# A change to a kernel

A Trainium2 kernel in Tile. Each change is traced through the code before it is run; then its result is given, and at the end why.

## The inputs

From the reference program:

~~~python
D_MODEL = 1024
BATCH = 1
SEQ = 2048
DEPTH = 1
DEC_BATCH = 8
DEC_SEQ = 1
PAST_LEN = 16384
PAGE_SIZE = 128
MIX_WIDTH = D_MODEL
MLSTM_WIDTH = MIX_WIDTH // 2
POOL_WIDTH = MIX_WIDTH - MLSTM_WIDTH
N_HEADS = 4
HEAD_DIM = MLSTM_WIDTH // N_HEADS
POOL_WINDOWS = (2, 4, 8, 16)
N_POOL_GROUPS = len(POOL_WINDOWS)
POOL_GROUP_DIM = POOL_WIDTH // N_POOL_GROUPS
POOL_BUF = max(POOL_WINDOWS) - 1
D_FF = 4 * D_MODEL
CHUNK = 64
EPS = 1e-6
IN_COLS = 4 * MLSTM_WIDTH + 2 * N_HEADS + POOL_WIDTH
kernel_name = "hymba_mlstm_pool_adaln_step"
_drawn_inputs = setup_inputs
def setup_inputs(seed: int = 0) -> dict:
    key = jax.random.key(seed)
    ks = jax.random.split(key, 24)
    nrm = jax.random.normal
    f32 = jnp.float32
    d = {}
    d['x_prompt'] = nrm(ks[0], (BATCH, SEQ, D_MODEL), f32)
    d['x_sample'] = nrm(ks[1], (DEC_BATCH, DEC_SEQ, D_MODEL), f32)
    d['c_prompt'] = nrm(ks[2], (BATCH, D_MODEL), f32)
    d['c_sample'] = nrm(ks[3], (DEC_BATCH, D_MODEL), f32)
    d['state_C'] = nrm(ks[4], (DEPTH, DEC_BATCH, N_HEADS, HEAD_DIM, HEAD_DIM), f32) * HEAD_DIM ** -0.5
    d['state_n'] = nrm(ks[5], (DEPTH, DEC_BATCH, N_HEADS, HEAD_DIM), f32) * 0.5
    d['state_m'] = nrm(ks[6], (DEPTH, DEC_BATCH, N_HEADS), f32)
    d['state_pool'] = nrm(ks[7], (DEPTH, DEC_BATCH, POOL_BUF, POOL_WIDTH), f32)
    d['w_ada'] = nrm(ks[8], (DEPTH, D_MODEL, 6 * D_MODEL), f32) * D_MODEL ** -0.5
    d['b_ada'] = nrm(ks[9], (DEPTH, 6 * D_MODEL), f32) * 0.02
    d['g_pre1'] = 1.0 + 0.05 * nrm(ks[10], (DEPTH, D_MODEL), f32)
    d['g_post1'] = 1.0 + 0.05 * nrm(ks[11], (DEPTH, D_MODEL), f32)
    d['w_in'] = nrm(ks[12], (DEPTH, D_MODEL, IN_COLS), f32) * D_MODEL ** -0.5
    d['b_ig'] = 0.1 * nrm(ks[13], (DEPTH, N_HEADS), f32)
    d['b_fg'] = jnp.linspace(3.0, 6.0, N_HEADS, dtype=f32)[None, :] + 0.1 * nrm(ks[14], (DEPTH, N_HEADS), f32)
    d['g_head'] = 1.0 + 0.05 * nrm(ks[15], (DEPTH, HEAD_DIM), f32)
    d['w_pool'] = nrm(ks[16], (DEPTH, N_POOL_GROUPS, POOL_GROUP_DIM, POOL_GROUP_DIM), f32) * POOL_GROUP_DIM ** -0.5
    d['pool_scale'] = 0.5 + 0.1 * nrm(ks[17], (DEPTH, POOL_WIDTH), f32)
    d['w_out'] = nrm(ks[18], (DEPTH, MIX_WIDTH, D_MODEL), f32) * MIX_WIDTH ** -0.5
    d['g_pre2'] = 1.0 + 0.05 * nrm(ks[19], (DEPTH, D_MODEL), f32)
    d['g_post2'] = 1.0 + 0.05 * nrm(ks[20], (DEPTH, D_MODEL), f32)
    d['w_up'] = nrm(ks[21], (DEPTH, D_MODEL, D_FF), f32) * D_MODEL ** -0.5
    d['w_down'] = nrm(ks[22], (DEPTH, D_FF, D_MODEL), f32) * D_FF ** -0.5
    return d
def setup_inputs(seed=0):
    import zlib
    import numpy as np
    out = dict(_drawn_inputs(seed))
    spreads = {}
    factors = {'g_head': 2.814}
    for name, (base, spread) in spreads.items():
        noise = np.random.default_rng([zlib.crc32(name.encode()), seed]).standard_normal(out[name].shape)
        drawn = base * np.exp(spread * noise) if base else spread * noise
        out[name] = __import__('jax').numpy.asarray(drawn.astype(out[name].dtype))
    for name, factor in factors.items():
        out[name] = (out[name] * factor).astype(out[name].dtype)
    return out
~~~

## The kernel

This version passes the check below. Parts that the changes do not touch are left out, as marked.

~~~python
from contextlib import ExitStack
import concourse.bass as bass
import concourse.tile as tile
from concourse import mybir
from concourse._compat import with_exitstack
F32 = mybir.dt.float32
F32R = mybir.dt.float32r
BF16 = mybir.dt.bfloat16
I32 = mybir.dt.int32
AF = mybir.ActivationFunctionType
ALU = mybir.AluOpType
AX = mybir.AxisListType
PSUM = bass.MemoryType.PSUM
DRAM = bass.MemoryType.DRAM
P = 128
D = 1024
KT = D // P
H = 4
HD = 128
WM = H * HD
NS = 8
T = 512
NCH = T // P
TS = T + NS
UC = 256
# ... lines 26 to 29 left out
WARM_UP = 10
LOADED = 3
DFF = 4 * D
# ... lines 33 to 36 left out
        self.engine, self.tc, self.pinned = engine, tc, pinned
# ... lines 38 to 53 left out
):
# ... lines 55 to 58 left out
    S = x_prompt.shape[1]
    NB = S // T
# ... lines 61 to 64 left out
    w_ada_v = w_ada[0].rearrange("(k p) n -> p k n", p=P)
    w_in_v = w_in[0].rearrange("(k p) n -> p k n", p=P)
    w_out_v = w_out[0].rearrange("(k p) n -> p k n", p=P)
    w_up_v = w_up[0].rearrange("(k p) n -> p k n", p=P)
    w_down_v = w_down[0].rearrange("(k p) n -> p k n", p=P)
    const = ctx.enter_context(tc.tile_pool(name="const", bufs=1))
    acts = ctx.enter_context(tc.tile_pool(name="acts", bufs=3))
    wts = ctx.enter_context(tc.tile_pool(name="wts", bufs=4))
    rows = ctx.enter_context(tc.tile_pool(name="rows", bufs=2))
    small = ctx.enter_context(tc.tile_pool(name="small", bufs=3))
    dram = ctx.enter_context(tc.tile_pool(name="dram", bufs=1, space=DRAM))
# ... lines 76 to 78 left out
    def mm_bank():
        return bank("mm", 3)
    def tr_bank():
        return bank("tr", 2)
    def ml_bank():
        return bank("ml", 3)
    ident = const.tile([P, P], F32, name="ident")
# ... lines 86 to 92 left out
    def split(dst_hi, dst_lo, src, hi_eng=None):
        if hi_eng is None or hi_eng is act:
            act.copy(out=dst_hi, in_=src)
        else:
            hi_eng.tensor_copy(out=dst_hi, in_=src)
        dve.tensor_tensor(out=dst_lo, in0=src, in1=dst_hi.bitcast(F32), op=ALU.subtract)
    def fetch_unit(view):
        nk, n = view.shape[1:]
        raw = wts.tile([P, KT, UC], F32, name="raw", bufs=2)
        rv = raw.rearrange("p a b -> p (a b)")[:, :nk * n].rearrange("p (a b) -> p a b", b=n)
        sync.dma_start(out=rv, in_=view)
        return rv
    def split_unit(rv, gates=False):
        nk, n = rv.shape[1:]
        pieces = []
        m = 2 * UC // n
        for i in range(nk // m):
            hi = wts.tile([P, 2, UC + 8], F32R, name="whi", bufs=6)
            lo = wts.tile([P, 2, UC + 8], F32R, name="wlo", bufs=6)
# ... lines 112 to 114 left out
            split(hv[:, :, :n], lv[:, :, :n], rv[:, m * i:m * i + m, :])
            if gates:
                pool.tensor_copy(out=hv[:, :, n:], in_=gate_w[0][:, m * i:m * i + m])
                pool.tensor_copy(out=lv[:, :, n:], in_=gate_w[1][:, m * i:m * i + m])
            pieces += [(hv[:, kk], lv[:, kk]) for kk in range(m)]
        return pieces
    V0, O0, G0, U0 = 2 * WM, 3 * WM, 4 * WM, 4 * WM + 2 * H
    SH1, SC1, GA1, SH2, SC2, GA2 = (range(i * D // UC, (i + 1) * D // UC) for i in range(6))
    cols2 = [*SH2, *SC2]
    n_later = max(NB - 1, 1)
# ... lines 125 to 148 stand in the diff
                    yield next(up)
                for j in range(D // UC):
                    if b == 0:
                        yield cut(w_down_v[:, c * KT:(c + 1) * KT], 0, j)
                    else:
                        k0, hf = c * KT + j % 2 * 4, j // 2
                        yield w_down_v[:, k0:k0 + 4, hf * 512:(hf + 1) * 512]
    units_ahead, fetched = weight_units(), []
    def prefetch():
        unit = next(units_ahead, None)
        if unit is not None:
            fetched.append(fetch_unit(unit))
    def next_unit(gates=False):
        unit = split_unit(fetched.pop(0), gates)
        prefetch()
        return unit
    steps = []
    def tick():
        while steps:
            try:
                next(steps[0])
                return
            except StopIteration:
                steps.pop(0)
# ... lines 173 to 175 left out
    def proj(jobs, unit, xh, xl, w_stationary, order=None, ticks=0):
        order = order or (range(KT),)
        k_first, k_last = order[0][0], order[-1][-1]
        def step(out, a, b, j, k):
# ... lines 180 to 182 left out
            mh = xh[k // 4][:, k % 4, a:b]
            ml = xl[k // 4][:, k % 4, a:b]
# ... lines 185 to 200 left out
        for _ in range(3):
# ... lines 202 to 208 left out
    NM = NS + 1
    QP = 32
    NR = 3 * QP + NM + 1
    sel = const.tile([NR, NM], F32, name="sel")
# ... lines 213 to 224 left out
    sh_c = const.tile([P, 2, KT, NM], F32, name="sh_c")
    sc_c = const.tile([P, 2, KT, NM], F32, name="sc_c")
# ... lines 227 to 230 left out
    pscale = vcol[:, 16:20]
    def mod(raw, rt):
        mp = mm_bank()[:, :UC]
        for k0 in range(0, KT, 4):
# ... lines 235 to 237 left out
        act.copy(out=rt[:NR - 1], in_=mp[:NR - 1])
    def mod_load(u):
        raw = fetched.pop(0)
        rt = small.tile([NR, UC], F32, name="rt", bufs=2)
# ... lines 242 to 244 left out
    def cols_out(part, c0, rt):
# ... lines 246 to 250 left out
        k0 = c0 % D // P
# ... lines 252 to 257 left out
    def mod_cols(part, u):
        raw, rt = mod_load(u)
        return lambda: mod(raw, rt), lambda: cols_out(part, u * UC, rt)
    ga_sd = dram.tile([2, NS, D], F32, name="ga_sd")
    def mod_rows(part, u, g_post, ga_b):
        raw, rt = mod_load(u)
        c0 = u * UC % D
# ... lines 265 to 274 left out
    extras, late = [], []
# ... lines 276 to 285 left out
    def load_rows(src, p):
        xt = rows.tile([P, D], F32, name="xt", bufs=3)
        sync.dma_start(out=xt[:p], in_=src)
        return xt
    def scale_rows(xt, p, pin=False):
        junk = rows.tile([P, D], BF16, name="junk", bufs=1)
        ssq = small.tile([P, 1], F32, name="ssq")
# ... lines 293 to 303 left out
    def prenorm_steps(part, tiles, sample, xh, xl):
# ... lines 305 to 308 left out
        if sample is not None:
            tp = tr_bank()
# ... lines 311 to 318 left out
        for half in range(2):
            if half:
                xts = ahead + [scale_rows(load_rows(tiles[3], P), P, part == 0)]
                yield
                yield
            for k2 in range(KT // 2):
                tp = tr_bank().rearrange("p (k t) -> p k t", k=2)
                for kk in range(2):
                    k = 2 * k2 + kk
                    for i, xt in enumerate(xts):
                        pe.transpose(tp[:, kk, i * P:(i + 1) * P], xt[:, k * P:(k + 1) * P], ident)
                for kk in range(2):
                    k = 2 * k2 + kk
                    yt = rows.tile([P, TS // 2], F32, name="yt", bufs=2)[:, :2 * P]
                    act.activation(out=yt, in_=tp[:, kk], func=AF.Identity,
                                   scale=sc_c[:, part, k, 0:1], bias=sh_c[:, part, k, 0:1])
                    a = half * 2 * P
                    split(xh[k // 4][:, k % 4, a:a + 2 * P], xl[k // 4][:, k % 4, a:a + 2 * P], yt, hi_eng=dve)
                if half == 0 and k2 == 1:
                    ahead.append(scale_rows(load_rows(tiles[2], P), P, part == 0))
                yield
    def post_norm(halves, tmp, p, res, ga, dst):
        xt = rows.tile([P, D], F32, name="xt", bufs=3)
        sync.dma_start(out=xt[:p], in_=res)
        junk = rows.tile([P, D], BF16, name="junk", bufs=1)
        sq = small.tile([P, 2], F32, name="sq2", bufs=5)
        hw = D // 2
        for i, src in enumerate(halves):
            act.activation(out=junk[:p, i * hw:(i + 1) * hw], in_=src, func=AF.Square, accum_out=sq[:p, i:i + 1])
        ssq = small.tile([P, 1], F32, name="ssq")
        dve.tensor_tensor(out=ssq[:p], in0=sq[:p, 0:1], in1=sq[:p, 1:2], op=ALU.add)
        r = rsqrt_mean(ssq[:p], D, p, 1)
        for i, src in enumerate(halves):
            sl = slice(i * hw, (i + 1) * hw)
# ... lines 353 to 359 stand in the diff
        ssq = small.tile([P, 1], F32, name="ssq")
        dve.tensor_reduce(out=ssq[:p], in_=sq[:p], op=ALU.add, axis=AX.X)
        r = rsqrt_mean(ssq[:p], D, p, 1)
# ... lines 363 to 369 stand in the diff
        return [x1_d[b * T + i * P:b * T + (i + 1) * P] for i in range(NCH)]
    def y_tiles(b):
        return [y_d[b * T + i * P:b * T + (i + 1) * P] for i in range(NCH)]
    def spans(b):
        return [(0, TS // 2), (TS // 2, TS)] if b == 0 else [(0, T)]
    with tc.tile_pool(name="start", bufs=1) as sp0:
        c_t = sp0.tile([NM, D], F32, name="c_t")
        e_t = sp0.tile([P, KT, NM], F32, name="e_t")
        sync.dma_start(out=c_t[0:1], in_=c_prompt)
        sync.dma_start(out=c_t[1:NM], in_=c_sample)
        first = [u for i in range(D // UC) for u in (i, D // UC + i)]
        raws = {}
        def load_first(us):
            for u in us:
                raws[u] = sp0.tile([P, KT, UC], F32, name="raw0", bufs=6)
                sync.dma_start(out=raws[u], in_=w_ada_v[:, :, u * UC:(u + 1) * UC])
        xrows = [rows.tile([P, D], F32, name="xt", bufs=3) for _ in range(3)]
        xrows += [sp0.tile([P, D], F32, name=n) for n in ("x3", "xs")]
# ... lines 388 to 394 stand in the diff
        sync.dma_start(out=vec_in[8:16], in_=g_pre2[0].rearrange("(k p) -> k p", p=P))
        sync.dma_start(out=vec_in[16:20], in_=pool_scale[0].rearrange("(k p) -> k p", p=P))
# ... lines 397 to 415 stand in the diff
        cv = cps[:, :KT * NM].rearrange("p (k n) -> p k n", n=NM)
        cT = scT[:, :, :NM]
        act.activation(out=e_t, in_=cv, func=AF.Tanh, scale=0.5)
        dve.scalar_tensor_tensor(out=e_t, in0=e_t, scalar=1.0, in1=cv, op0=ALU.add, op1=ALU.mult)
        dve.tensor_scalar(out=cT, in0=e_t, scalar1=0.5, scalar2=None, op0=ALU.mult)
        vps = tr_bank()
        pe.transpose(vps[:, 0:24], vec_in, ident[:24, :24])
# ... lines 423 to 425 left out
        def square_first(tiles):
            ssq = small.tile([P, H], F32, name="hq")
            pool.memset(ssq, 1.0)
            for n, i in enumerate(tiles):
                p = P if i < NCH else NS
                junk = rows.tile([P, D], BF16, name="junk", bufs=1)
                act.activation(out=junk[:p], in_=xrows[i][:p], func=AF.Square, accum_out=ssq[:p, n:n + 1])
            return ssq
        def scale_first(tiles, ssq):
            r = rsqrt_mean(ssq, D, P, H)
            for n, i in enumerate(tiles):
                p = P if i < NCH else NS
                dve.tensor_scalar(out=xrows[i][:p], in0=xrows[i][:p], scalar1=r[:p, n:n + 1], scalar2=None,
                                  op0=ALU.mult)
# ... lines 440 to 446 stand in the diff
                act.copy(out=xT[:, 4 * hf:4 * hf + 4, i * P:i * P + p], in_=tp)
        xh0 = [acts.tile([P, 4, TS], F32R, name="hi4") for _ in range(2)]
        xl0 = [acts.tile([P, 4, TS], F32R, name="lo4") for _ in range(2)]
        def modulate(k):
# ... lines 451 to 462 stand in the diff
                a, p = (t * P, P) if t < NCH else (T, NS)
                for k in (2 * i, 2 * i + 1):
                    (wh, wl), mh, ml = unit[k % 2], *(x[k // 4][:, k % 4, a:a + p] for x in (xh0, xl0))
                    for n, (l, r) in enumerate([(mh, wh), (mh, wl), (ml, wh)]):
                        pe.matmul(out, lhsT=l, rhs=r, start=k == n == 0 and t % 2 == 0,
                                  stop=k == KT - 1 and n == 2 and (t % 2 == 1 or t == NCH))
        pairs = [(first[i], first[i + 1]) for i in range(0, len(first), 2)]
        def rt_of(u):
            return bias[:, u * UC:(u + 1) * UC]
        def cols(i, which):
            u = pairs[i][which]
            cols_out(0, u * UC, rt_of(u))
        pinned.append(True)
        early, rest = range(2), range(2, NCH + 1)
        v = [v_pair(i) for i in range(len(pairs))]
# ... lines 478 to 516 stand in the diff
        prefetch()
        prefetch()
        x_cur = (xh0, xl0)
    with tc.tile_pool(name="p1c", bufs=1) as p1c, tc.tile_pool(name="p1", bufs=1) as p1:
        selh = p1c.tile([36, H, P], F32R, name="selh")
        selh_f = p1.tile([36, H, P], F32, name="kw", bufs=2)
        pool.memset(selh_f, 0.0)
        for off in (0, 32):
# ... lines 525 to 527 left out
        e127 = p1c.tile([P, P], F32, name="e127")
# ... lines 529 to 531 left out
        ones8 = p1c.tile([NS, P], F32, name="ones8")
        pool.memset(ones8, 1.0)
        zrow = p1c.tile([H, P], F32, name="zrow")
        pool.memset(zrow, 0.0)
        pool.memset(selh_f, 0.0)
        rhls, quads = [], []
        for i in range(2):
            rhl = p1c.tile([36, P], F32R, name=f"rhl{i}")
            dve.tensor_copy(out=rhl, in_=selh_f[:, 0])
            rhls.append(rhl)
# ... lines 542 to 549 stand in the diff
            dve.tensor_scalar(out=icnt[:, g], in0=icnt[:, g], scalar1=float(w), scalar2=None, op0=ALU.min)
        dve.reciprocal(out=icnt, in_=icnt)
        msel = p1c.tile([NS * BUF, H, NS], F32, name="msel")
        pool.memset(msel, 1.0)
        for g, w in enumerate(WINDOWS):
            pool.affine_select(out=msel[:, g], in_=msel[:, g], pattern=[[-BUF, NS]], base=-(BUF + 1 - w),
                               channel_multiplier=1, compare_op=ALU.is_ge, fill=0.0)
            pool.affine_select(out=msel[:, g], in_=msel[:, g], pattern=[[BUF, NS]], base=BUF - 1,
                               channel_multiplier=-1, compare_op=ALU.is_ge, fill=0.0)
        C = p1c.tile([P, H, HD + 1], F32, name="C")
        pool.memset(C, 0.0)
        m_init = p1c.tile([H, 1], F32, name="m_init")
        pool.memset(m_init, 0.0)
        ucar = p1c.tile([P, H, BUF], F32, name="ucar")
        pool.memset(ucar, 0.0)
        vt = p1c.tile([P, NCH, H, HD + 1], F32, name="vt")
        pool.memset(vt[:, :, :, HD:], 1.0)
        vs = p1c.tile([NS, H, HD + 1], F32, name="vs")
        pool.memset(vs[:, :, HD:], 1.0)
        gs = p1c.tile([NS, 2 * H], F32, name="gs")
        ga_b = [p1c.tile([P, 512], F32, name=f"ga1b{i}") for i in range(2)]
        def logsig(out, x, p, shape):
            e = small.tile([P] + shape, F32, name="lse")[:p]
            dve.scalar_tensor_tensor(out=e, in0=x, scalar=-1.0, in1=x, op0=ALU.mult, op1=ALU.max)
            act.activation(out=e, in_=e, func=AF.Exp, scale=-1.0)
            act.activation(out=e, in_=e, func=AF.Ln, bias=one_t[:p])
            dve.scalar_tensor_tensor(out=out, in0=x, scalar=0.0, in1=e, op0=ALU.min, op1=ALU.subtract)
        def head_out(num, em, p, hv, junk):
            nd = small.tile([P, H], F32, name="nd")[:p]
            den = num[:, :, HD]
# ... lines 580 to 588 left out
        def head_mix(hv, p, sig, mh, ml, a):
            tp = tr_bank()[:, :H * p].rearrange("p (h t) -> p h t", h=H)
# ... lines 591 to 597 left out
        def sample_heads(q, k, hvs):
            sm = p1.tile([NS, H], F32, name="s_m")
            sync.dma_start(out=sm, in_=state_m[0])
            lf = small.tile([NS, H], F32, name="s_lf")
# ... lines 602 to 604 left out
            dve.tensor_tensor(out=g, in0=lf, in1=sm, op=ALU.add)
# ... lines 606 to 609 left out
            dve.tensor_tensor(out=w, in0=ig, in1=m, op=ALU.subtract)
            act.activation(out=w, in_=w, func=AF.Exp)
            a = p1.tile([NS, H], F32, name="s_a")
            dve.tensor_tensor(out=a, in0=g, in1=m, op=ALU.subtract)
            act.activation(out=a, in_=a, func=AF.Exp)
            em = p1.tile([NS, H], F32, name="s_em")
            act.activation(out=em, in_=m, func=AF.Exp, scale=-1.0)
            amask = p1.tile([NS, NS, H], F32, name="s_am")
            dve.tensor_tensor(out=amask, in0=a[:, None, :].broadcast_to([NS, NS, H]),
                              in1=ident[:NS, :NS, None].broadcast_to([NS, NS, H]), op=ALU.mult)
            bp = ml_bank()
            pe.matmul(bp[:, :NS * H], lhsT=ones8, rhs=amask.rearrange("p a b -> p (a b)"), start=True, stop=True)
            ab = p1.tile([P, NS, H], F32, name="s_ab")
            act.copy(out=ab, in_=bp[:, :NS * H].rearrange("p (a b) -> p a b", b=H))
            prod = p1.tile([P, H, NS], F32, name="s_prod")
            dve.tensor_tensor(out=prod, in0=q[:, :, T:], in1=k[:, :, T:], op=ALU.mult)
            sp = ml_bank()
            for h in range(H):
                pe.matmul(sp[:NS, h:h + 1], lhsT=prod[:, h], rhs=one_t, start=True, stop=True)
            s = p1.tile([NS, H], F32, name="s_s")
            dve.tensor_tensor(out=s, in0=sp[:NS, :H], in1=w, op=ALU.mult)
# ... lines 631 to 639 stand in the diff
                dve.tensor_copy(out=qm[:, b, :, b], in_=q[:, :, T + b])
            nt = p1.tile([NS * H, HD], F32, name="s_nt")
            sync.dma_start(out=nt, in_=state_n[0].rearrange("b h d -> (b h) d"))
            npz = tr_bank()
            pe.transpose(npz[:, :NS * H], nt, ident[:NS * H, :NS * H])
            nT = p1.tile([P, NS, H], F32, name="s_nT")
            dve.tensor_copy(out=nT, in_=npz[:, :NS * H].rearrange("p (a b) -> p a b", b=H))
# ... lines 647 to 698 stand in the diff
            act.copy(out=nts, in_=np2[:NS * H, :HD])
            sync.dma_start(out=n_sample[0].rearrange("b h d -> (b h) d"), in_=nts)
            hv = num[:, :, :HD]
            head_out(num, em, NS, hv, p1.tile([P, H, HD], F32, name="kw", bufs=2)[:NS])
            hvs.append(hv)
# ... lines 704 to 709 stand in the diff
            def v_out(j, vp, i, p):
                dst = vt[:, i] if i < NCH else vs
                act.copy(out=dst[:, 2 * j:2 * j + 2, :HD], in_=vp[:, :UC].rearrange("p (h d) -> p h d", h=2))
                if j == 1:
                    dst = gz[:, i] if i < NCH else gs
                    dve.tensor_tensor(out=dst, in0=vp[:, UC:], in1=bgate[:p], op=ALU.add)
            todo = [(i, P, i * P) for i in range(NCH)] + ([(NCH, NS, T)] if b == 0 else [])
            for j in range(2):
                if j == 0 and b == 0:
                    for vp, (i, p, _) in zip(v_first, todo):
# ... lines 720 to 723 left out
                n = UC + 2 * H if j == 1 else UC
                for grp in (todo[:2], todo[2:]):
                    vps = [mm_bank()[:p, :n] for _, p, _ in grp]
                    proj([(vp, a, a + p, None) for vp, (_, p, a) in zip(vps, grp)], unit, xh, xl, False,
                         None if j else (LOW, HIGH))
                    for vp, (i, p, _) in zip(vps, grp):
                        v_out(j, vp, i, p)
                finish()
            logsig(gz[:, :, H:], gz[:, :, H:], P, [NCH, H])
            q = p1.tile([P, H, TS], F32, name="q")
            k = p1.tile([P, H, TS], F32, name="k")
            def chunk_gates(c, m_init):
                rhl, quad = rhls[c % 2], quads[c % 2]
                gp = tr_bank()
                pe.transpose(gp[:H, 0:P], gz[:, c, H:], ident)
                pe.transpose(gp[:H, P:2 * P], gz[:, c, :H], ident)
                lf = p1.tile([H, 2, P], F32, name="lf", bufs=1)
                act.copy(out=lf, in_=gp[:H, :2 * P].rearrange("p (a t) -> p a t", a=2))
# ... lines 742 to 768 left out
            def chunk_weights(c):
# ... lines 770 to 777 left out
                wp = ml_bank().rearrange("p (h t) -> p h t", h=H)
# ... lines 779 to 791 left out
                kp = tr_bank().rearrange("p (h t) -> p h t", h=H)
                for h in range(H):
                    pe.transpose(kp[:, h], k[:, h, t0:t1], ident)
                kw = p1.tile([P, H, HD], F32, name="kw", bufs=2)
# ... lines 796 to 803 left out
            def chunk_heads(c, w, ae):
                t0, t1 = c * P, (c + 1) * P
                num = p1.tile([P, H, HD + 1], F32, name="num", bufs=2)
# ... lines 807 to 812 left out
                for g in range(2):
                    qc = ml_bank()[:, :2 * (HD + 1)].rearrange("p (h e) -> p h e", h=2)
# ... lines 815 to 823 left out
            def chunk_state(c, kw, al):
                for g in range(2):
                    up = ml_bank()[:, :2 * (HD + 1)].rearrange("p (h e) -> p h e", h=2)
# ... lines 827 to 870 left out
            def u_or_o(dst, off, func, scale, j0=0, j1=2):
                for j in range(j0, j1):
                    unit = next_unit()
                    finish = start_extra()
                    for jj in range(2):
                        for s0, s1 in sps:
                            mp = mm_bank()[:, :s1 - s0]
                            proj([(mp, s0, s1, jj)], unit, xh, xl, True, None, 1 if b == 0 and dst is uext else 2)
                            act.activation(out=dst[:, 2 * j + jj, off + s0:off + s1], in_=mp, func=func, scale=scale)
                    finish()
            u_or_o(uext, BUF, AF.Copy, 1.0)
            mh = [None, p1.tile([P, 4, TS], F32R, name="q")]
            ml = [None, p1.tile([P, 4, TS], F32R, name="k")]
# ... lines 884 to 887 left out
            def pool_sums(g):
# ... lines 889 to 891 left out
                while width < win:
                    nxt = p1.tile([P, nw], F32, name="ps_a" if width in (1, 4) else "ps_b")
                    lo = 2 * width - 1
                    dve.tensor_tensor(out=nxt[:, lo:], in0=cur[:, lo:], in1=cur[:, lo - width:nw - width], op=ALU.add)
                    cur = nxt
                    width *= 2
                pd = p1.tile([P, TS], F32, name="pd", bufs=2)
                u_now = uext[:, g, BUF:nw]
                dve.scalar_tensor_tensor(out=pd[:, :T], in0=cur[:, BUF:], scalar=1.0 / win, in1=u_now,
                                         op0=ALU.mult, op1=ALU.subtract)
                if b == 0:
                    dve.tensor_tensor(out=pd[:, :16], in0=cur[:, BUF:BUF + 16], in1=icnt[:, g], op=ALU.mult)
                    dve.tensor_tensor(out=pd[:, :16], in0=pd[:, :16], in1=u_now[:, :16], op=ALU.subtract)
                    sp = tr_bank()
                    pe.matmul(sp[:, :NS], lhsT=spool[:, g], rhs=msel[:, g], start=True, stop=True)
                    us = uext[:, g, nw:]
                    dve.tensor_tensor(out=pd[:, T:], in0=sp[:, :NS], in1=us, op=ALU.add)
# ... lines 909 to 929 stand in the diff
                up = tr_bank()
                for g in range(H):
                    pe.transpose(up[:BUF, g * P:(g + 1) * P], uext[:, g, T:T + BUF], ident)
                ur = p1.tile([P, H, P], F32, name="mx", bufs=1).rearrange("p a b -> p (a b)")[:BUF]
                act.copy(out=ur, in_=up[:BUF])
                sync.dma_start(out=pool_prompt[0, 0], in_=ur)
            if b == 0:
                up = tr_bank()
                for g in range(H):
                    pe.transpose(up[:NS, g * P:(g + 1) * P], uext[:, g, BUF + T:], ident)
                ur = p1.tile([P, H, P], F32, name="mx", bufs=1).rearrange("p a b -> p (a b)")[:BUF]
                act.copy(out=ur[:NS], in_=up[:NS])
# ... lines 942 to 944 left out
            mh[0] = acts.tile([P, 4, TS], F32R, name="hi4")
            ml[0] = acts.tile([P, 4, TS], F32R, name="lo4")
            m_init = m_last[0]
            if b < NB - 1:
                x_cur = prenorm(0, x_tiles(b + 1), None)
            else:
                x_cur = prenorm(1, x1_tiles(0), x1_d[S:]) if NB > 1 else None
            tick()
            for c in range(NCH):
                head_mix(hvs[c], P, sig, mh[0], ml[0], c * P)
            if b == 0:
                head_mix(hv_s[0], NS, sig, mh[0], ml[0], T)
            res = []
            for n, w in (("sig", TS), ("uext", BUF + TS)):
                rt = p1.tile([P, H, w], F32, name=n).rearrange("p a b -> p (a b)")
                res += [[rt[:, i * 512:(i + 1) * 512] for i in (0, 1)], [rt[:, i * 512:(i + 1) * 512] for i in (2, 3)]]
            todo = [(i, P, i * P) for i in range(NCH)]
            if b == 0:
                todo.append((NCH, NS, T))
                res.append([p1.tile([P, H, HD], F32, name="hv", bufs=4).rearrange("p a b -> p (a b)")[:NS]
# ... lines 965 to 996 left out
        act.copy(out=nf, in_=np3[:H, :HD])
# ... lines 998 to 1001 left out
    with tc.tile_pool(name="p2c", bufs=1) as p2c, tc.tile_pool(name="p2", bufs=1) as p2:
# ... lines 1003 to 1016 left out
        def finish_t(acc):
            for i in range(NCH + 1):
                p, a = (P, i * P) if i < NCH else (NS, T)
                halves = []
                for hf in range(2):
                    tp = tr_bank()
# ... lines 1023 to 1033 left out
        def down_rows(b, c, fh, fl, acc):
            last = c == DFF // CHUNK_FF - 1
            if last:
                res = []
                if b == NB - 1:
                    for n in ("hi4", "lo4"):
                        xr = acts.tile([P, 4, TS], F32R, name=n).rearrange("p a b -> p (a b)").bitcast(F32)
                        res += [xr[:, :D], xr[:, D:2 * D]]
                    for i in range(NCH):
                        sync.dma_start(out=res[i], in_=x1_tiles(b)[i])
            sqs = [small.tile([P, 2], F32, name="sq2", bufs=5) for _ in range(NCH)] if last else None
            for hf in range(2):
                mps = [ml_bank() for _ in range(3)] + [mm_bank()]
                for kk in range(2):
                    k0 = c * KT + 4 * kk
                    unit = next_unit()
                    for i in range(NCH):
                        mp, t0, t1 = mps[i], i * P, (i + 1) * P
                        for k in range(4):
                            (wh, wl), fhk, flk = unit[k], fh[kk][:, k, t0:t1], fl[kk][:, k, t0:t1]
                            for n, (l, r) in enumerate([(fhk, wh), (fhk, wl), (flk, wh)]):
# ... lines 1055 to 1059 left out
                        dst = acc[2 * i + hf][:, :512]
                        if c == 0:
                            act.copy(out=dst, in_=mp)
                        else:
                            dve.tensor_tensor(out=dst, in0=mp, in1=dst, op=ALU.add)
                        if last:
                            junk = rows.tile([P, D], BF16, name="junk", bufs=1)
                            act.activation(out=junk[:, :512], in_=dst, func=AF.Square, accum_out=sqs[i][:, hf:hf + 1])
# ... lines 1068 to 1074 stand in the diff
            acc = [p2.tile([P, TS], F32, name=f"acc{j}") for j in range(KT)]
            for c in range(DFF // CHUNK_FF):
                fh, fl = [], []
                for g in range(2):
                    fp = acts if (2 * c + g) % 4 == 0 else p2
                    fh.append(fp.tile([P, 4, TS], F32R, name="hi4", bufs=3))
                    fl.append(fp.tile([P, 4, TS], F32R, name="lo4", bufs=3))
                    for j in range(2):
                        f0 = c * CHUNK_FF + g * 512 + j * UC
                        unit = next_unit()
                        finish = start_extra()
                        todo = [(s0, s1, jj) for jj in range(2) for s0, s1 in sps]
                        n = 2 if f0 == 0 else 1
                        for i in range(0, len(todo), n):
                            jobs = [(mm_bank()[:, :s1 - s0], s0, s1, jj) for s0, s1, jj in todo[i:i + n]]
                            proj(jobs, unit, xh, xl, True, (LOW, HIGH) if f0 == 0 else None)
                            for mp, s0, s1, jj in jobs:
                                if b == 0 and f0 == 0:
                                    rt = ft = rows.tile([P, TS // 2], F32, name="yt", bufs=2)[:, :s1 - s0]
                                else:
                                    rt, ft = (p2.tile([P, T], F32, name=n, bufs=2)[:, :s1 - s0]
                                              for n in ("relu", "fsq"))
                                act.activation(out=rt, in_=mp, func=AF.Relu)
                                dve.tensor_tensor(out=ft, in0=rt, in1=rt, op=ALU.mult)
                                split(fh[g][:, 2 * j + jj, s0:s1], fl[g][:, 2 * j + jj, s0:s1], ft)
                        finish()
                if c == DFF // CHUNK_FF - 1 and b < NB - 1:
# ... lines 1102 to 1117 left out
def kernel(**inputs):
# ... lines 1119 to 1125 left out
    for name in _INS:
        a = _np.ascontiguousarray(inputs[name])
        arrays[f"in_{name}_dram"] = a
        args.append(nc.dram_tensor(f"in_{name}_dram", a.shape, _mybir.dt.from_np(a.dtype), kind="ExternalInput").ap())
    outs = _outs(inputs["x_prompt"].shape[1])
    for i, (shape, dtype) in enumerate(outs):
        dt = _mybir.dt.from_np(_np.dtype(dtype))
        args.append(nc.dram_tensor(f"out_{i}_dram", shape, dt, kind="ExternalOutput").ap())
# ... lines 1134 to 1137 left out
~~~

## The check

Each version is built for the chip and then run in the instruction-level simulator with its race detector on. The run must end, and the outputs must be finite and agree with the reference within bounds. A version can fail by a data race, a semaphore race, a deadlock, NaN or inf, wrong values, a read of memory that it has not written, or a refusal by the build. The simulator fills memory that was never written with NaN and refuses most reads of bytes that still belong to an earlier tile. Tile gives a tile its slot at its first write; tiles of one tag take their slots in the order in which the code first writes them, while other ready work may be reordered; a deadlock over slots is found when the kernel is built.

## Change 1, to the kernel above

~~~diff
--- before.py
+++ after.py
@@ -125,24 +125,31 @@
     ada1 = [[*GA1]] + [[] for _ in range(NB - 1)]
     for b in range(n_later):
         ada1[min(b + 1, NB - 1)] += cols2[b * len(cols2) // n_later:(b + 1) * len(cols2) // n_later]
+    folded_d = dram.tile([WM, D], F32, name="folded_d")
+    folded_v = folded_d.rearrange("(k p) n -> p k n", p=P)
     def weight_units():
         def cut(view, c0, j=0):
             return view[:, :, c0 + j * UC:c0 + (j + 1) * UC]
-        def beside(units, ada):
-            ada = list(ada)
+        def ada(u):
+            return cut(w_ada_v, u * UC)
+        def w_out_half(half, hf):
+            return w_out_v[:, 4 * half:4 * half + 4, hf * 512:(hf + 1) * 512]
+        def beside(units, others):
+            others = list(others)
             for unit in units:
                 yield unit
-                if ada:
-                    yield cut(w_ada_v, ada.pop(0) * UC)
+                if others:
+                    yield others.pop(0)
         for b in range(NB):
             yield from beside(
                 [cut(w_in_v, V0, j) for j in range(b == 0, 2)]
-                + [cut(w_in_v, c0, j) for c0 in (0, WM, U0, O0) for j in range(2)], ada1[b])
+                + [cut(w_in_v, c0, j) for c0 in (0, WM, U0, O0) for j in range(2)],
+                [ada(u) for u in ada1[b]] + [w_out_half(1, hf) for hf in range(2) if b == 0])
             for hf in range(2):
-                for k0 in (4, 0):
-                    yield w_out_v[:, k0:k0 + 4, hf * 512:(hf + 1) * 512]
+                yield folded_v[:, :, hf * 512:(hf + 1) * 512]
+                yield w_out_half(0, hf)
         for b in range(NB):
-            up = beside([cut(w_up_v, 0, j) for j in range(DFF // UC)], GA2 if b == 0 else ())
+            up = beside([cut(w_up_v, 0, j) for j in range(DFF // UC)], [ada(u) for u in GA2] if b == 0 else ())
             n_up = CHUNK_FF // UC
             for c in range(DFF // CHUNK_FF):
                 for _ in range(n_up + (len(GA2) if b == 0 and c == 0 else 0)):
@@ -353,7 +360,7 @@
             dve.scalar_tensor_tensor(out=tmp[i], in0=src, scalar=r, in1=ga[i][:p], op0=ALU.mult, op1=ALU.mult)
             pool.tensor_tensor(out=xt[:p, sl], in0=xt[:p, sl], in1=tmp[i], op=ALU.add)
         sync.dma_start(out=dst, in_=xt[:p])
-    def finish_norm(scaled, sq, p, x_src, dst, xt=None):
+    def finish_norm(scaled, sq, p, x_src, dst, xt=None, by_half=False):
         if xt is None:
             xt = rows.tile([P, D], F32, name="xt", bufs=3)
             sync.dma_start(out=xt[:p], in_=x_src)
@@ -363,7 +370,10 @@
         for hf, src in enumerate(scaled):
             xv = xt[:p, hf * 512:(hf + 1) * 512]
             dve.scalar_tensor_tensor(out=xv, in0=src, scalar=r, in1=xv, op0=ALU.mult, op1=ALU.add)
-        sync.dma_start(out=dst, in_=xt[:p])
+            if by_half:
+                sync.dma_start(out=dst[:, hf * 512:(hf + 1) * 512], in_=xv)
+        if not by_half:
+            sync.dma_start(out=dst, in_=xt[:p])
     def x_tiles(b):
         return [x_d[b * T + i * P:b * T + (i + 1) * P] for i in range(NCH)]
     def x1_tiles(b):
@@ -388,7 +398,8 @@
         def load_x(i):
             sync.dma_start(out=xrows[i][:P if i < NCH else NS], in_=x_tiles(0)[i] if i < NCH else xs_d)
         gate_f = sp0.tile([P, KT, 2 * H], F32, name="gate_f")
-        load_first(first[:1])
+        for i in range(NCH + 1):
+            load_x(i)
         vec_in = sp0.tile([24, P], F32, name="vec_in")
         pool.memset(vec_in, 0.0)
         sync.dma_start(out=vec_in[0:8], in_=g_pre1[0].rearrange("(k p) -> k p", p=P))
@@ -397,19 +408,18 @@
         sync.dma_start(out=vec_in[20:21], in_=g_head)
         bias = sp0.tile([NR, 2 * D], F32, name="bias")
         sync.dma_start(out=bias[NR - 1:], in_=b_ada[:, :2 * D])
-        load_x(0)
-        load_x(1)
-        load_first(first[1:2])
+        load_first(first[:4])
+        v_raw = fetch_unit(w_in_v[:, :, V0:V0 + UC])
+        load_first(first[4:6])
         sync.dma_start(out=bgate[:, 0:H], in_=b_ig.broadcast_to([P, H]))
         sync.dma_start(out=bgate[:, H:], in_=b_fg.broadcast_to([P, H]))
-        sync.dma_start(out=gate_f, in_=w_in_v[:, :, G0:U0])
-        for i in range(2, NCH + 1):
-            load_x(i)
-        load_first(first[2:6])
-        v_raw = fetch_unit(w_in_v[:, :, V0:V0 + UC])
-        wp = ml_bank()
-        for _ in range(WARM_UP):
-            pe.matmul(wp[:, :P], lhsT=ident, rhs=ident, start=True, stop=True)
+        wp = mm_bank()
+        v_banks = [ml_bank() for _ in range(3)]
+        v_first = [v_banks[i // 2][:, i % 2 * UC:(i % 2 + 1) * UC] for i in range(NCH)] + [v_banks[2][:NS, :UC]]
+        def warm_up(n):
+            for _ in range(n):
+                pe.matmul(wp[:, :P], lhsT=ident, rhs=ident, start=True, stop=True)
+        warm_up(WARM_UP)
         cps = tr_bank()
         for k in range(KT):
             pe.transpose(cps[:, k * NM:(k + 1) * NM], c_t[:, k * P:(k + 1) * P], ident[:NM, :NM])
@@ -440,7 +450,7 @@
         def transpose_first(i):
             p = P if i < NCH else NS
             for hf in range(2):
-                tp = ml_bank()[:, :4 * p].rearrange("p (k t) -> p k t", k=4)
+                tp = tr_bank()[:, :4 * p].rearrange("p (k t) -> p k t", k=4)
                 for kk in range(4):
                     k = 4 * hf + kk
                     pe.transpose(tp[:, kk], xrows[i][:p, k * P:(k + 1) * P], ident[:p, :p])
@@ -451,12 +461,13 @@
             y = xT[:, k, :T]
             act.activation(out=y, in_=y, func=AF.Identity, scale=sc_c[:, 0, k, 0:1], bias=sh_c[:, 0, k, 0:1])
             y = xT[:, k, T:]
-            dve.tensor_tensor(out=y, in0=y, in1=sc_c[:, 0, k, 1:NM], op=ALU.mult)
-            dve.tensor_tensor(out=y, in0=y, in1=sh_c[:, 0, k, 1:NM], op=ALU.add)
+            pool.tensor_tensor(out=y, in0=y, in1=sc_c[:, 0, k, 1:NM], op=ALU.mult)
+            pool.tensor_tensor(out=y, in0=y, in1=sh_c[:, 0, k, 1:NM], op=ALU.add)
             split(xh0[k // 4][:, k % 4], xl0[k // 4][:, k % 4], xT[:, k], hi_eng=dve)
         def v_pair(i):
             modulate(2 * i)
             modulate(2 * i + 1)
+            yield
             unit = split_unit(v_raw[:, 2 * i:2 * i + 2])
             yield
             for t, out in enumerate(v_first):
@@ -478,39 +489,45 @@
         def mods(i, which):
             u = pairs[i][which]
             mod(raws[u], rt_of(u))
-        scale_first(early, square_first(early))
-        mods(0, 0)
+        ssq = square_first(early)
+        scale_first(early, ssq)
         ssq = square_first(rest)
-        transpose_first(0)
-        load_first(first[6:])
-        mods(0, 1)
-        transpose_first(1)
+        for t in early:
+            transpose_first(t)
         scale_first(rest, ssq)
-        cols(0, 0)
-        mods(1, 0)
-        cols(0, 1)
         for t in rest:
             transpose_first(t)
-        v_banks = [ml_bank() for _ in range(3)]
-        v_first = [v_banks[i // 2][:, i % 2 * UC:(i % 2 + 1) * UC] for i in range(NCH)] + [v_banks[2][:NS, :UC]]
+        def mod_pair(i):
+            for which in range(2):
+                mods(i, which)
+            for which in range(2):
+                cols(i, which)
+        mod_pair(0)
+        load_first(first[6:])
+        sync.dma_start(out=gate_f, in_=w_in_v[:, :, G0:U0])
+        next(v[0], None)
+        mods(1, 0)
         mods(1, 1)
         cols(1, 0)
-        next(v[0])
+        cols(1, 1)
+        next(v[0], None)
+        next(v[1], None)
         mods(2, 0)
-        cols(1, 1)
+        next(v[0], None)
+        next(v[1], None)
         mods(2, 1)
-        next(v[1])
         cols(2, 0)
-        next(v[0], None)
         cols(2, 1)
+        next(v[1], None)
+        next(v[2], None)
+        next(v[2], None)
         mods(3, 0)
-        next(v[2])
         mods(3, 1)
         cols(3, 0)
-        next(v[1], None)
         cols(3, 1)
-        next(v[3])
         next(v[2], None)
+        next(v[3], None)
+        next(v[3], None)
         next(v[3], None)
         pinned.clear()
         split(*gate_w, gate_f)
@@ -542,8 +559,25 @@
             quad = p1c.tile([68, P], F32, name=f"quad{i}")
             pool.memset(quad, 0.0)
             quads.append(quad)
-        wpl = p1c.tile([P, H, P], F32, name="wpl")
+        wpl = p1.tile([P, H, HD], F32, name="kw", bufs=2)
         sync.dma_start(out=wpl, in_=w_pool[0].rearrange("g c d -> c g d"))
+        wp_t = p1c.tile([P, H, P], F32, name="wp_t")
+        wp_ps = tr_bank().rearrange("p (g c) -> p g c", g=H)
+        for g in range(H):
+            pe.transpose(wp_ps[:, g], wpl[:, g], ident)
+        for g in range(H):
+            act.activation(out=wp_t[:, g], in_=wp_ps[:, g], func=AF.Copy, scale=pscale[:, g:g + 1])
+        def fold(hf):
+            raw = fetched.pop(0)
+            prefetch()
+            def product():
+                for g in range(H):
+                    fp = mm_bank()
+                    pe.matmul(fp, lhsT=wp_t[:, g], rhs=raw[:, g], start=True, stop=True)
+                    act.copy(out=raw[:, g], in_=fp)
+            def store():
+                sync.dma_start(out=folded_v[:, :, hf * 512:(hf + 1) * 512], in_=raw)
+            return product, store
         icnt = p1c.tile([P, H, 16], F32, name="icnt")
         pool.iota(icnt, pattern=[[0, H], [1, 16]], base=1, channel_multiplier=0, allow_small_or_imprecise_dtypes=True)
         for g, w in enumerate(WINDOWS):
@@ -631,9 +665,16 @@
             kp = tr_bank()
             for h in range(H):
                 pe.transpose(kp[:NS, h * HD:(h + 1) * HD], k[:, h, T:], ident)
-            kw = p1.tile([P, H, HD], F32, name="kw", bufs=2)[:NS]
-            dve.tensor_tensor(out=kw, in0=kp[:NS].rearrange("p (h d) -> p h d", h=H),
-                              in1=w[:, :, None].broadcast_to([NS, H, HD]), op=ALU.mult)
+            quarters = [slice(h * QP, h * QP + NS) for h in range(H)]
+            kw = p1.tile([3 * QP + NS, HD], F32, name="s_kw")
+            pool.memset(kw, 0.0)
+            vq = p1.tile([3 * QP + NS, HD + 1], F32, name="s_vq")
+            aq = p1.tile([3 * QP + NS, 1], F32, name="s_aq")
+            for h, at in enumerate(quarters):
+                dve.tensor_scalar(out=kw[at], in0=kp[:NS, h * HD:(h + 1) * HD], scalar1=w[:, h:h + 1], scalar2=None,
+                                  op0=ALU.mult)
+                dve.tensor_copy(out=vq[at], in_=vs[:, h])
+                dve.tensor_copy(out=aq[at], in_=a[:, h:h + 1])
             qm = p1.tile([P, NS, H, NS], F32, name="s_qm")
             pool.memset(qm, 0.0)
             for b in range(NS):
@@ -647,52 +688,41 @@
             n1 = p1.tile([P, NS, H], F32, name="s_n1")
             num = p1.tile([P, H, HD + 1], F32, name="num", bufs=2)[:NS]
             yield
-            turns = [(g, b) for g in range(2) for b in range(NS)]
             room = [acts.tile([P, 4, TS], F32R, name=n) for n in ("hi4", "lo4")]
             slots = [t.rearrange("p a b -> p (a b)").bitcast(F32)[:, :16 * (HD + 1)]
                      .rearrange("p (s h e) -> p s h e", s=4, h=4)[:, i] for t in room for i in range(4)]
-            def load(i):
-                g, b = turns[2 * i]
-                for bb in range(2):
-                    sync.dma_start(out=slots[i][:, 2 * bb:2 * bb + 2, :HD],
-                                   in_=state_C[0, b + bb, 2 * g:2 * g + 2].rearrange("h d e -> d h e"))
-            for i in range(LOADED):
-                load(i)
-            def ready(g, b):
-                hs = slice(2 * g, 2 * g + 2)
-                n = turns.index((g, b))
-                if n % 2 == 0 and n // 2 + LOADED < len(slots):
-                    load(n // 2 + LOADED)
-                ct = slots[n // 2][:, 2 * (n % 2):2 * (n % 2) + 2]
-                dve.tensor_copy(out=ct[:, :, HD], in_=nT[:, b, hs])
-                km = small.tile([NR, UC], F32, name="rt", bufs=2)[:NS].rearrange("p (h d) -> p h d", h=2)
-                dve.tensor_scalar(out=km, in0=kw[:, hs], scalar1=ident[:NS, b:b + 1], scalar2=None, op0=ALU.mult)
-                return ct, km
-            coming = ready(*turns[0])
-            for g in range(2):
-                hs = slice(2 * g, 2 * g + 2)
-                qc = ml_bank()[:NS, :2 * (HD + 1)].rearrange("p (h e) -> p h e", h=2)
-                for b in range(NS):
-                    ct, km = coming
-                    if turns.index((g, b)) + 1 < len(turns):
-                        coming = ready(*turns[turns.index((g, b)) + 1])
-                    for h in range(2):
-                        pe.matmul(qc[:, h], lhsT=qm[:, b, 2 * g + h], rhs=ct[:, h],
-                                  start=b == 0 and h == 0, stop=b == NS - 1 and h == 1)
-                    up = ml_bank()[:, :2 * (HD + 1)].rearrange("p (h e) -> p h e", h=2)
-                    for h in range(2):
-                        pe.matmul(up[:, h], lhsT=km[:, h], rhs=vs[:, 2 * g + h], start=h == 0, stop=h == 1)
-                    for h in range(2):
-                        dve.scalar_tensor_tensor(out=ct[:, h], in0=ct[:, h], scalar=ab[:, b, 2 * g + h:2 * g + h + 1],
-                                                 in1=up[:, h], op0=ALU.mult, op1=ALU.add)
-                    sync.dma_start(out=C_sample[0, b, hs].rearrange("h d e -> d h e"), in_=ct[:, :, :HD])
-                    dve.tensor_copy(out=n1[:, b, hs], in_=ct[:, :, HD])
-                    yield
-                for hh in range(2):
-                    h = 2 * g + hh
-                    act.activation(out=num[:, h], in_=qc[:, hh], func=AF.Copy, scale=a[:, h:h + 1])
-                    dve.scalar_tensor_tensor(out=num[:, h], in0=vs[:, h], scalar=s[:, h:h + 1], in1=num[:, h],
-                                             op0=ALU.mult, op1=ALU.add)
+            def load(b):
+                sync.dma_start(out=slots[b][:, :, :HD], in_=state_C[0, b].rearrange("h d e -> d h e"))
+            for b in range(LOADED):
+                load(b)
+            def ready(b):
+                if b + LOADED < NS:
+                    load(b + LOADED)
+                dve.tensor_copy(out=slots[b][:, :, HD], in_=nT[:, b])
+                km = small.tile([NR, UC], F32, name="rt", bufs=2)[:3 * QP + NS, :HD]
+                dve.tensor_scalar(out=km, in0=kw, scalar1=sel[:3 * QP + NS, b:b + 1], scalar2=None, op0=ALU.mult)
+                return km
+            coming = ready(0)
+            qc = ml_bank()[:, :HD + 1]
+            for b in range(NS):
+                ct, km = slots[b], coming
+                if b + 1 < NS:
+                    coming = ready(b + 1)
+                for h, at in enumerate(quarters):
+                    pe.matmul(qc[at], lhsT=qm[:, b, h], rhs=ct[:, h], start=b == 0, stop=b == NS - 1)
+                ups = [ml_bank()[:, :2 * (HD + 1)].rearrange("p (g e) -> p g e", g=2) for _ in range(2)]
+                for h, at in enumerate(quarters):
+                    pe.matmul(ups[h % 2][:, h // 2], lhsT=km[at], rhs=vq[at], start=h < 2, stop=h >= 2)
+                for h in range(H):
+                    dve.scalar_tensor_tensor(out=ct[:, h], in0=ct[:, h], scalar=ab[:, b, h:h + 1],
+                                             in1=ups[h % 2][:, h // 2], op0=ALU.mult, op1=ALU.add)
+                sync.dma_start(out=C_sample[0, b].rearrange("h d e -> d h e"), in_=ct[:, :, :HD])
+                dve.tensor_copy(out=n1[:, b], in_=ct[:, :, HD])
+                yield
+            for h, at in enumerate(quarters):
+                act.activation(out=num[:, h], in_=qc[at], func=AF.Copy, scale=aq[at])
+                dve.scalar_tensor_tensor(out=num[:, h], in0=vs[:, h], scalar=s[:, h:h + 1], in1=num[:, h],
+                                         op0=ALU.mult, op1=ALU.add)
             np2 = tr_bank()
             pe.transpose(np2[:NS * H, :HD], n1.rearrange("p a b -> p (a b)"), ident)
             nts = p1.tile([NS * H, HD], F32, name="s_nt")
@@ -704,6 +734,8 @@
         for b in range(NB):
             extras += [(lambda u=u: mod_rows(0, u, g_post1, ga_b)) if u in GA1 else (lambda u=u: mod_cols(1, u))
                        for u in ada1[b]]
+            if b == 0:
+                extras += [lambda hf=hf: fold(hf) for hf in range(2)]
             xh, xl = x_cur
             sps = spans(b)
             gz = p1.tile([P, NCH, 2 * H], F32, name="gz")
@@ -909,21 +941,17 @@
                     dve.scalar_tensor_tensor(out=pd[:, T:], in0=pd[:, T:], scalar=1.0 / win, in1=us,
                                              op0=ALU.mult, op1=ALU.subtract)
                 return pd
-            def pool_map(g, pd):
-                for s0, s1 in sps:
-                    pp = ml_bank()[:, :s1 - s0]
-                    pe.matmul(pp, lhsT=wpl[:, g], rhs=pd[:, s0:s1], start=True, stop=True)
-                    act.activation(out=mh[1][:, g, s0:s1], in_=pp, func=AF.Copy, scale=pscale[:, g:g + 1])
-                    dve.scalar_tensor_tensor(out=ml[1][:, g, s0:s1], in0=pp, scalar=pscale[:, g:g + 1],
-                                             in1=mh[1][:, g, s0:s1].bitcast(F32), op0=ALU.mult, op1=ALU.subtract)
+            def pool_split(g, pd):
+                n = sps[-1][1]
+                split(mh[1][:, g, :n], ml[1][:, g, :n], pd[:, :n])
             pds = [pool_sums(g) for g in range(2)]
             u_or_o(sig, 0, AF.Tanh, 0.5, 0, 1)
             for g in range(2):
-                pool_map(g, pds[g])
+                pool_split(g, pds[g])
             pds += [pool_sums(g) for g in range(2, H)]
             u_or_o(sig, 0, AF.Tanh, 0.5, 1, 2)
             for g in range(2, H):
-                pool_map(g, pds[g])
+                pool_split(g, pds[g])
             if b < NB - 1:
                 dve.tensor_copy(out=ucar, in_=uext[:, :, T:T + BUF])
             else:
@@ -1068,7 +1096,8 @@
                             pool.tensor_tensor(out=dst, in0=dst, in1=ga_b[hf], op=ALU.mult)
                             if hf:
                                 finish_norm([acc[2 * i + h][:, :512] for h in range(2)], sqs[i], P, x1_tiles(b)[i],
-                                            y_tiles(b)[i], res[i] if res else None)
+                                            y_tiles(b)[i], res[i] if res else None,
+                                            b == NB - 1 and i == NCH - 1)
         for b in range(NB):
             xh, xl = x_cur
             sps = spans(b)
~~~

### Trace

1. Hunks in order.
- `weight_units`: new DRAM tile `folded_d` [512, 1024]; block 0 gains two extra units `w_out_half(1, hf)`; the out-projection units become `folded_v` and `w_out_half(0, hf)`. All use tag `raw`, bufs 2.
- `finish_norm`: `by_half` stores `xt` in two halves.
- Start DMAs reordered (`xrows`, `raw0` bufs 6, `v_raw`, `gate_f`); `wp` moves to the `mm` tag; `v_banks` (three `ml`) created earlier.
- `transpose_first`: `ml` to `tr`.
- `modulate`: sample columns move to `pool`; `v_pair` gains a `yield`; the pinned sequence is rewritten.
- `wpl` moves to tag `kw`; new `wp_t`, `wp_ps`, `fold`.
- `sample_heads`: `kw`, `vq`, `aq` of 104 partitions; one `qc` bank, two `ups` banks per sample; `km` from `sel`.
- `extras` gains `fold`; `pool_map` becomes `pool_split`; the last hunk passes `by_half`.

2. Unit and extra order in block 0. NB = 2048/512 = 4. `ada1[0]` is GA1, four units; others = 4 + 2 = 6. Main units: V1, q0, q1, k0, k1, U0, U1, O0, O1. The stream is V1, GA, q0, GA, q1, GA, k0, GA, k1, w_out(1,0), U0, w_out(1,1), U1, O0, O1, folded0, w_out(0,0), folded1, w_out(0,1). `extras` is four `mod_rows`, then `fold(0)`, `fold(1)`, the same order. `start_extra` is left out.

3. Is `folded_d` read before it is written? `fetched` runs two ahead. `fold(1)` starts after `next_unit` of U0 and is stored in the `finish()` of the next trip, that of U1. The fetch of folded0 is traced in `next_unit` of O0: at `fold(1)` the list becomes [U1, O0], at U1 [O0, O1], at O0 [O1, folded0]. Both stores are traced earlier, on a `dram` pool tile that Tile tracks. Two stores of 512 columns over 4 k-blocks cover [512, 1024].

4. `raw` slots around `fold`. With the fold unit in slot A, the tile that `prefetch()` takes next may have to wait for A, which waits for `store`. Main unit k1 sat in B and is already split; U0 loads into B. `product` needs only `wp_t`, an `mm` bank and A. U1's load is traced before the store on `sync`, but it only gets its slot after release, the shape that `mod_rows` has with `raw, rt = mod_load(u)`; a tile without a slot is held while other ready work goes on. No cycle is formed.

5. Fold arithmetic. `wpl[c, g, d]` transposed gives `wp_ps[d, g, c]`; the scale `pscale[:, g]` is per partition d. The matmul gives sum over d of `wp_t[d, c] * w_out[512 + 128g + d, n]`, 512 fp32 columns, one bank. `pool_split` hands raw `pd` to `mh[1]`, whose unit comes first as `k0 = 4` did. The product is equal. `wpl` in tag `kw` takes the second slot beside `selh_f` and is freed after four transposes.

6. Start sequence. Each `v_pair` needs three `next` calls: v[0], v[1], v[2], v[3] each receive three, in order 0, 1, 2, 3 for the matmul stage, so `start=k == n == 0 and t % 2 == 0` comes first. Modulate i follows `cols(i, 1)`: pair 1 columns precede `next(v[1])`, pair 2 precede `next(v[2])`, pair 3 precede `next(v[3])`. `load_first(first[6:])` follows `mod_pair(0)`, which frees two of six `raw0` slots. `v_banks` hold all three `ml` slots, and the other start users are now `mm` and `tr`. `cps` and `vps` are read before the transposes need their `tr` slots. The `pool` operands `xT`, `sc_c`, `sh_c` are SBUF. `gate_f` is loaded before `split(*gate_w, gate_f)`.

7. Partition operands in `sample_heads`. `quarters` = 0:8, 32:40, 64:72, 96:104, all quadrant starts. `dve.tensor_scalar(out=kw[at], in0=kp[:NS, ...], scalar1=w[...])` has a PSUM input and a pointer scalar at partition 0. `vq[at]` and `aq[at]` are written and read only at `at`. `kw` is memset before the 104-row read. The final `scalar_tensor_tensor` has `vs`, `s`, `num` all at 0. The `qc[at]` matmuls write four quadrants of one bank, each with its own `start` at b = 0; the Trainium skill, "PSUM — Partial Sum Buffer", states that groups in different quadrants of a bank are independent.

8. `ml` slots in the sample loop. The tag has three: `qc` holds one for eight trips, `ups` takes two per trip and frees them after the four `dve` reads. The old code left the same two for `up` and neighbours. Whether a chunk function holds an `ml` tile across a tick lies in lines left out.

9. Row tiles in `ups`. h = 0, 1, 2, 3 use row tiles 0, 32, 64, 96. Banks: h0 to `ups[0]`, h1 to `ups[1]`, h2 to `ups[0]`, h3 to `ups[1]`. So h0 and h2 are different row tiles writing one bank on all 128 partitions, columns 0:129 and 129:258, with only h1 between them on the queue. The same PSUM page warns that different row tiles cannot use one bank at once and that software has to order them; the measured result is a collision error. Tile gives two TensorE instructions queue order only. No printed line puts a wait between h0 and h2. The old code had K = 8 at partition 0 for both heads, one row tile. This is an unordered bank conflict on every trip b = 0..7. The flags alone are sound: h2 with `start=False` finds bits cleared by h0 and overwrites.

10. The mask. The old mask `ident[:NS, b:b + 1]` selected row b. The new one is `sel[:104, b:b + 1]`. `sel` is [NR, NM] with NM = 9 and NR = 96 + 9 + 1 = 106: four quarters of nine rows plus a bias row, serving nine conditioning rows with the prompt at 0. For that job `sel[32q + j, j] = 1` for j = 0..8, which makes column b select row 32q + b, the sample's row in `kw`. Its construction is left out, so this stays consistent but unconfirmed.

11. `by_half` writes `dst[:, 0:512]` and `dst[:, 512:1024]`, each after its `dve` write to `xv`; disjoint ranges. Loads: `slots` has 8 entries of [4, 129], b runs 0..7, and `load(b + 3)` stops at b = 4. Space: `wp_t` replaces `wpl` in `p1c`; the new `p1` tiles add about 1 KiB.

12. Weighing. Steps 2 to 8, 10 and 11 show no fault in printed lines. Step 9 leaves a PSUM bank conflict between row tiles 0 and 64 in `ups[0]` and between 32 and 96 in `ups[1]`, closed by no line, met in the first sample trip of block 0, after the start and fold work. A slot deadlock in step 8 or a wrong mask in step 10 rest on unseen lines and rank below. The forecast is a data race on a PSUM bank.

Verdict before the run: it fails with a data race (chance of passing: 42 in 100).

### Result

The version failed with a data race.

~~~text
PsumBankConflict: PSUM bank conflict (core 0): PE WRITE(ml_2442) and the earlier PE WRITE(ml_2442) both use PSUM bank 5, partitions 0-31, and nothing orders them: the earlier instruction is PE instruction #1285 and engine PE is only synchronized with PE instructions through #1249. PSUM collision: two Tensor Engine matmuls from different row tiles (stationary operands at SBUF partitions 0 and 64, tiling mode 32x128) write the same PSUM bank quadrant (partitions 0-127 and 0-127) without ordering. The PE array runs different row tiles of one tiling mode concurrently; on trn2 this is NRT error 1004 (PSUM_COLLISION) at 4 or more fp32 columns per matmul and silently wrong sums at 1-2 columns.
Prior Instruction I-2444 :  PE Matmult wait:S[DVE_49]>=326 out=[dt.float32@ml_2442_set:[[512, 128], [1, 129]]] in=[dt.float32@s_vq_2326_set:[[129, 8], [1, 129]], dt.float32@rt_2431_set:[[256, 8], [1, 128]]] start_tensor_calc=True stop_tensor_calc=False tile_size=(32, 128) tile_position=(0, 0) 
Current Instruction I-2446 :  PE Matmult out=[dt.float32@ml_2442_set+129:[[512, 128], [1, 129]]] in=[dt.float32@s_vq_2326_set+8256:[[129, 8], [1, 129]], dt.float32@rt_2431_set+16384:[[256, 8], [1, 128]]] start_tensor_calc=False stop_tensor_calc=True tile_size=(32, 128) tile_position=(64, 0)  update:S[PE_49]+=6
~~~

## Trying a fix

Step 9 found this. I-2444 and I-2446 are h = 0 and h = 2, row tiles 0 and 64, both writing `ml_2442`, which is `ups[0]`, in bank 5. Each head needs its own PSUM tile; one at a time also fits three `ml` slots beside `qc`.

~~~diff
--- before.py
+++ after.py
@@ -711,10 +711,9 @@
                 for h, at in enumerate(quarters):
                     pe.matmul(qc[at], lhsT=qm[:, b, h], rhs=ct[:, h], start=b == 0, stop=b == NS - 1)
-                ups = [ml_bank()[:, :2 * (HD + 1)].rearrange("p (g e) -> p g e", g=2) for _ in range(2)]
                 for h, at in enumerate(quarters):
-                    pe.matmul(ups[h % 2][:, h // 2], lhsT=km[at], rhs=vq[at], start=h < 2, stop=h >= 2)
-                for h in range(H):
+                    up = ml_bank()[:, :HD + 1]
+                    pe.matmul(up, lhsT=km[at], rhs=vq[at], start=True, stop=True)
                     dve.scalar_tensor_tensor(out=ct[:, h], in0=ct[:, h], scalar=ab[:, b, h:h + 1],
-                                             in1=ups[h % 2][:, h // 2], op0=ALU.mult, op1=ALU.add)
+                                             in1=up, op0=ALU.mult, op1=ALU.add)
                 sync.dma_start(out=C_sample[0, b].rearrange("h d e -> d h e"), in_=ct[:, :, :HD])
                 dve.tensor_copy(out=n1[:, b], in_=ct[:, :, HD])
~~~

Every `up` receives one matmul from one row tile. A later head can reuse its bank only after the `dve` read of the earlier tile, which itself waits for that matmul, so the writes are ordered. One live `up` suffices beside `qc`, which lowers the slot demand. What remains is a fault that the race hid: the left-out rows of `sel` as mask. It looks less likely than a pass. Chance of passing: 79 in 100.

The patched version passed the check.

The run confirms the patch in the simulator; it was not run on a chip. It cures the fault: no `up` tile takes matmuls from two row tiles, and the row tiles at 0, 32, 64 and 96 stay. It gives up the paired banks: with `qc` holding one of three `ml` slots, h = 2 waits until an earlier `up` has been read. No other printed place shows the slip.

## Why change 1 failed

The rule is in the message and in the Trainium skill, "PSUM — Partial Sum Buffer": different row tiles may not use one bank at once, and software must order them. Disjoint columns do not help, and these writes of 129 fp32 columns would harm a chip where they overlap (not run). The earlier kernel also put two heads in one bank, but `km[:, h]` and `vs[:, 2 * g + h]` both started at partition 0: one row tile.

The trace in hindsight. Step 9 decided it. Step 4 names the wrong unit: the load that `fold` traces ahead of its `store` is `w_out_half(1, 1)` for `fold(0)` and O0 for `fold(1)`; the load of U1 is traced by `next_unit` of U0. The slip did not bear on the result.

The second pair, 32 and 96 in `ups[1]`, was not reported; the patch removes it too. Steps 2 to 4 rested on the left-out `start_extra`, step 8 on left-out chunk code, step 10 on a guess at `sel`. The failing version was built, which settles the slot doubts of steps 4 and 8. The patched version keeps `fold`, the four `qc[at]` groups, `kw`, `vq`, `aq` and the `sel` mask, and its outputs agree with the reference. That supports steps 3, 5, 7 and 10 in the simulator.

To carry over. When a change moves small-K matmul operands to partitions 32, 64 or 96, list each matmul's row tile beside its PSUM tile. Two row tiles of one tiling mode that write one bank and quadrant need separate PSUM tiles, a wait or an explicit drain, even at disjoint columns.
